# A change to a kernel

A Trainium2 kernel in raw Bass. Each change is traced through the code before it is run; then its result is given, and at the end why.

## The inputs

From the reference program:

~~~python
D_MODEL = 1024
BATCH = 1
SEQ = 512
DEPTH = 2
CHUNK = 64
Q_BLOCK = 128
DSA_Q_BLOCK = 64
ROPE_THETA = 10000.0
HEAD_DIM = 64
LN_EPS = 1e-5
DIFF_HEADS = 4
DIFF_V_DIM = 2 * HEAD_DIM
DSA_HEADS = 8
IDX_HEADS = 4
DSA_TOPK_MAX = 256
IDX_W_SCALE = (IDX_HEADS * HEAD_DIM) ** -0.5
FOX_HEADS = 8
N_BRANCH = 3
BRANCH_WIDTH = 512
N_EXPERTS = 32
N_GROUPS = 4
EXPERTS_PER_GROUP = N_EXPERTS // N_GROUPS
TOP_K = 2
D_EXPERT = 512
MOE_BLOCK = 128
DEEPNORM_ALPHA = (2 * DEPTH) ** 0.25
DEEPNORM_BETA = (8 * DEPTH) ** -0.25
DIFF_QK_WIDTH = DIFF_HEADS * 2 * HEAD_DIM
DIFF_V_WIDTH = DIFF_HEADS * DIFF_V_DIM
DSA_WIDTH = DSA_HEADS * HEAD_DIM
IDX_Q_WIDTH = IDX_HEADS * HEAD_DIM
FOX_WIDTH = FOX_HEADS * HEAD_DIM
IN_SPLITS = (DIFF_QK_WIDTH, DIFF_QK_WIDTH, DIFF_V_WIDTH,
             DSA_WIDTH, DSA_WIDTH, DSA_WIDTH,
             IDX_Q_WIDTH, HEAD_DIM, IDX_HEADS,
             FOX_WIDTH, FOX_WIDTH, FOX_WIDTH, FOX_HEADS,
             N_BRANCH * D_MODEL)
def setup_inputs(seed: int = 0) -> dict:
    key = jax.random.key(seed)
    ks = jax.random.split(key, 20)
    def nrm(k, shape, scale):
        return jax.random.normal(k, shape, jnp.float32) * scale
    x = nrm(ks[0], (BATCH, SEQ, D_MODEL), 1.0)
    offset = jax.random.randint(ks[1], (BATCH, 1), 0, SEQ, dtype=jnp.int32)
    positions = offset + jnp.arange(SEQ, dtype=jnp.int32)[None, :]
    return {
        'x': x,
        'positions': positions,
        'ln_in_g': 1.0 + nrm(ks[2], (D_MODEL,), 0.02),
        'ln_in_b': nrm(ks[3], (D_MODEL,), 0.02),
        'w_in': nrm(ks[4], (DEPTH, D_MODEL, IN_WIDTH), D_MODEL ** -0.5),
        'b_forget': 3.0 + nrm(ks[5], (DEPTH, FOX_HEADS), 0.5),
        'diff_lam': nrm(ks[6], (DEPTH, 4, HEAD_DIM), 0.1),
        'diff_norm_g': 1.0 + nrm(ks[7], (DEPTH, DIFF_V_DIM), 0.02),
        'w_br': nrm(ks[8], (DEPTH, N_BRANCH, BRANCH_WIDTH, D_MODEL),
                    BRANCH_WIDTH ** -0.5 * DEEPNORM_BETA),
        'w_o': nrm(ks[9], (DEPTH, D_MODEL, D_MODEL), D_MODEL ** -0.5 * DEEPNORM_BETA),
        'ln1_g': 1.0 + nrm(ks[10], (DEPTH, D_MODEL), 0.02),
        'ln1_b': nrm(ks[11], (DEPTH, D_MODEL), 0.02),
        'w_router': nrm(ks[12], (D_MODEL, N_EXPERTS), D_MODEL ** -0.5),
        'b_router': nrm(ks[13], (N_EXPERTS,), 0.01),
        'w_gate': nrm(ks[14], (DEPTH, N_EXPERTS, D_MODEL, D_EXPERT), D_MODEL ** -0.5),
        'w_up': nrm(ks[15], (DEPTH, N_EXPERTS, D_MODEL, D_EXPERT), D_MODEL ** -0.5),
        'w_down': nrm(ks[16], (DEPTH, N_EXPERTS, D_EXPERT, D_MODEL),
                      D_EXPERT ** -0.5 * DEEPNORM_BETA),
        'ln2_g': 1.0 + nrm(ks[17], (DEPTH, D_MODEL), 0.02),
        'ln2_b': nrm(ks[18], (DEPTH, D_MODEL), 0.02),
    }
def setup_inputs(seed=0):
    import zlib
    import numpy as np
    out = dict(_drawn_inputs(seed))
    spreads = {}
    factors = {'diff_norm_g': 3.552}
    for name, (base, spread) in spreads.items():
        noise = np.random.default_rng([zlib.crc32(name.encode()), seed]).standard_normal(out[name].shape)
        drawn = base * np.exp(spread * noise) if base else spread * noise
        out[name] = __import__('jax').numpy.asarray(drawn.astype(out[name].dtype))
    for name, factor in factors.items():
        out[name] = (out[name] * factor).astype(out[name].dtype)
    return out
~~~

## The kernel

This version passes the check below. Parts that the changes do not touch are left out, as marked.

~~~python
import math
from contextlib import ExitStack
import numpy as np
import concourse.bass as bass
from concourse import mybir
ALU = mybir.AluOpType
ACT = mybir.ActivationFunctionType
AX = mybir.AxisListType
F32 = mybir.dt.float32
BF16 = mybir.dt.bfloat16
I32 = mybir.dt.int32
F32R = mybir.dt.float32r
U32 = mybir.dt.uint32
P = 128
T = 512
NT = T // P
D = 1024
KD = D // P
DEPTH = 2
HD = 64
CHUNK = 64
EPS = 1e-5
ALPHA = (2 * DEPTH) ** 0.25
SCALE = HD ** -0.5
NEG = -1e30
TAKEN = -3e38
TOPK = 128
NEXP = 32
NGRP = 4
EPG = NEXP // NGRP
DE = 512
FE = DE // P
BW = 512
KB = BW // P
IDX_H = 4
W_IN = 8012
COL = dict(dq=0, dk=512, dv=1024, sq=1536, sk=2048, sv=2560, iq=3072, ik=3328, iw=3392,
           fq=3396, fk=3908, fv=4420, ff=4932, g=4940)
BRANCHES = ("f", "d", "s")
WBR = dict(d=0, s=1, f=2)
PAIRS = 4
NSTEP = PAIRS * NT
Q_ORDER = (0, 3, 1, 2)
CAP = 64
# ... lines 45 to 54 stand in the diff
MAGIC = 12582912.0
PI_LO = 3.1415925
C1, C2 = 6.28125, 0.0019350051879882812
C3 = 2 * math.pi - C1 - C2
class Signal:
    def __init__(self, book, name, sem, turns=NTURN):
        self.book, self.sem, self.turns = book, sem, turns
        self.total = book.totals.setdefault(name, dict(pre=0, layer=0, pair=0, tail=0, post=0, over=0))
        self.marks = book.marks.setdefault(name, {})
        self.n = dict.fromkeys(self.total, 0)
        book.live[name] = self.n
    def tick(self, key=None, by=1):
        s = self.book.scope
        self.n[s] += by
        if key is not None:
            self.marks[key] = (s, self.n[s])
        return by
    def value(self, s, n, l, i):
        c = self.total
        layer = c["layer"] + self.turns * c["pair"] + c["tail"]
        if s == "pre":
            return n
        if s == "over":
            return i * c["over"] + (c["pre"] + n)
        if s == "layer":
            return l * layer + (c["pre"] + n)
        if s == "pair":
            return l * layer + i * c["pair"] + (c["pre"] + c["layer"] + n)
        if s == "tail":
            return l * layer + (c["pre"] + c["layer"] + self.turns * c["pair"] + n)
        return c["pre"] + DEPTH * layer + n
    def at(self, key, l=0, i=NTURN - 1):
        s, n = self.marks.get(key, ("pre", 0))
        return self.value(s, n, l, i)
    def start(self, l=0, i=0):
        return self.value(self.book.scope if self.book.scope == "pair" else "layer", 0, l, i)
    def now(self, l=0, i=NTURN - 1):
        return self.value(self.book.scope, self.n[self.book.scope], l, i)
class Book:
    def __init__(self):
        self.totals, self.marks, self.live, self.where, self.scope = {}, {}, {}, {}, "pre"
    def close(self):
        same = self.totals == self.live
        self.totals, self.live = {k: dict(v) for k, v in self.live.items()}, {}
        return same
class Bank:
    def __init__(self, book, b, tensor, full, read):
        self.t = tensor
        self.full = Signal(book, f"bank{b}", full)
        self.read = read
def trunk(nc, book, ins, out):
    (x, positions, ln_in_g, ln_in_b, w_in, b_forget, diff_lam, diff_norm_g, w_br, w_o, ln1_g, ln1_b,
     w_router, b_router, w_gate, w_up, w_down, ln2_g, ln2_b,
     c_f32, c_bf16, c_lam) = ins
    C = CAP
    x_rows = nc.dram_tensor("x_rows", [NBLK * C, D], F32).ap()
    y_rows = nc.dram_tensor("y_rows", [NBLK * C, D], F32).ap()
    with ExitStack() as ctx:
        def sb(name, shape, dt=F32):
            return ctx.enter_context(nc.sbuf_tensor(name, shape, dt))
        def signal(name, turns=NTURN):
            return Signal(book, name, ctx.enter_context(nc.semaphore(name)), turns)
        ps = ctx.enter_context(nc.psum_tensor("ps", [P, 8, 512], F32))
# ... lines 118 to 126 stand in the diff
        cb = sb("cb", [P, 5 * P + 8], BF16)
        ident, perm = (cf[:, i * P:(i + 1) * P] for i in range(2))
        iota_e = cf[:, 2 * P:2 * P + NEXP]
        iota_g = cf[:, 2 * P + NEXP:2 * P + 2 * NEXP]
        c0 = 2 * P + 2 * NEXP
        inv_freq, sign_half, m_half = cf[:, c0:c0 + 1], cf[:, c0 + 1:c0 + 2], cf[:, c0 + 2:c0 + 3]
        pick = cb[0:CROWS, 5 * P:5 * P + 8]
        identb, chunk_mask, causal_mask, tri, ones = (cb[:, i * P:(i + 1) * P] for i in range(5))
        zeros = sb("zeros", [P, NEXP])
        WRW = KD * NEXP + P - NEXP
        wr_hi, wr_lo = sb("wr_hi", [P, WRW], F32R), sb("wr_lo", [P, WRW], F32R)
        br = sb("br", [P, NEXP])
        b_f = sb("b_f", [P, 1])
        lamw = sb("lamw", [P, 8])
        laminit = sb("laminit", [P, 2])
        norm_g = sb("norm_g", [P, P])
        iw = sb("iw", [P, NT, IDX_H])
        small = sb("small", [P, 36])
        stats = sb("stats", [P, NT, 2, 6])
        moments = sb("moments", [P, NT, 2])
        rstd = sb("rstd", [P, NT])
        scr = sb("scr", [P, 18176])
        qT = scr[:, 0:2048].rearrange("p (b t) -> p b t", t=T)
        kT = scr[:, 2048:4096].rearrange("p (b t) -> p b t", t=T)
        v = scr[:, 4096:6144].rearrange("p (b t) -> p b t", t=T)
        yT = scr[:, 6144:10240].rearrange("p (b t) -> p b t", t=T)
        iqT = scr[:, 6144:7168].rearrange("p (b t) -> p b t", t=T)
        ikT = scr[:, 7168:7680]
        oT = scr[:, 10240:12288].rearrange("p (b t) -> p b t", t=T)
        pbuf = scr[:, 12288:14336].rearrange("p (n j k) -> p n j k", n=2, j=2)
        z = [scr[:, 12288:12800], scr[:, 12800:13312]]
        r1, r2 = scr[:, 13312:13824], scr[:, 13824:14336]
        gate = [scr[:, 12288:12800], scr[:, 12800:13312]]
        prod = scr[:, 13312:13824]
        ptb = scr[:, 14336:16384].rearrange("p (n w) -> p n w", n=2)
        wr = scr[:, 14336:14336 + KD * NEXP]
        relu = [scr[:, 14336:14848], scr[:, 14848:15360]]
        ffx, ffe = scr[0:8, 15360:15872], scr[0:8, 15872:16384]
        lamv = scr[:, 7680:7936].rearrange("p (a d) -> p a d", d=HD)
        score3 = sb("score3", [P, T])
        score = {1: scr[:, 7936:8192], 2: scr[:, 9216:9600], 3: score3[:, :]}
        zero_row = scr[:, 8192:9216]
        cT, c_rest = scr[0:8, 10240:10752], scr[0:8, 10752:11264]
        c_part = scr[0:8, 11264:11520].bitcast(BF16)
        c_parts = scr[0:CROWS, 9728:9984].bitcast(BF16)
        keep = scr[:, 16384:17152].bitcast(BF16)
# ... lines 173 to 180 stand in the diff
        hid = [scr[C:2 * C, 12288 + n * DE:12288 + (n + 1) * DE] for n in range(2)]
        hidT = [scr[:, 13312 + n * FE * C:13312 + (n + 1) * FE * C].rearrange("p (k c) -> p k c", c=C) for n in range(2)]
        RT = 14336
        affT = scr[0:NEXP, 12288:12800]
        iwT = scr[0:IDX_H, 5120:5632]
        aff = scr[:, RT:RT + 128].rearrange("p (t e) -> p t e", e=NEXP)
        sel = scr[:, RT + 128:RT + 256].rearrange("p (t e) -> p t e", e=NEXP)
        srt = scr[:, RT + 256:RT + 384].rearrange("p (g e) -> p g e", e=EPG)
        gsc = scr[:, RT + 384:RT + 416].rearrange("p (t g) -> p t g", g=8)
        gtop = scr[:, RT + 416:RT + 448].rearrange("p (t g) -> p t g", g=8)
        gidx = scr[:, RT + 448:RT + 480].bitcast(U32).rearrange("p (t g) -> p t g", g=8)
        gidf = scr[:, RT + 480:RT + 484]
        etop = scr[:, RT + 484:RT + 516].rearrange("p (t g) -> p t g", g=8)
        eidx = scr[:, RT + 516:RT + 548].bitcast(U32).rearrange("p (t g) -> p t g", g=8)
        eidf = scr[:, RT + 548:RT + 556].rearrange("p (k t) -> p k t", k=2)
        hot = scr[:, RT + 560:RT + 816].rearrange("p (k t e) -> p k t e", k=2, e=NEXP)
        both = scr[:, RT + 816:RT + 880].bitcast(BF16).rearrange("p (t e) -> p t e", e=NEXP)
        gm = scr[:, RT + 944:RT + 1072].rearrange("p (t e) -> p t e", e=NEXP)
        tmp = scr[:, RT + 1072:RT + 1200].rearrange("p (t e) -> p t e", e=NEXP)
        cum = scr[:, RT + 1200:RT + 1232]
        ovc = scr[:, RT + 1232:RT + 1264]
        base = scr[:, RT + 1264:RT + 1296]
        k8 = [scr[:, RT + 1296 + 8 * i:RT + 1304 + 8 * i].rearrange("p (k t) -> p k t", k=2) for i in range(8)]
        wts, rank, quo, bas, slotf, r8a, r8b, wsum = k8
        slot = scr[:, RT + 1360:RT + 1368].bitcast(U32).rearrange("p (k t) -> p k t", k=2)
        ovt = scr[0:1, RT + 1368:RT + 1368 + NOV * NEXP].rearrange("p (j e) -> p j e", e=NEXP)
        schedf = scr[0:1, RT + 1368 + NOV * NEXP:RT + 1368 + NOV * NEXP + 1 + NOV]
        wts_keep = sb("wts_keep", [P, 2, NT])
        slot_keep = sb("slot_keep", [P, 2, NT], U32)
        sched = sb("sched", [1, 1 + NOV], I32)
        neg_max = [small[:, 0:2], small[:, 2:4]]
        psum_row = [small[:, 4:6], small[:, 6:8]]
        rcp = [small[:, 8:10], small[:, 10:12]]
        rcl = [small[:, 12:13], small[:, 13:14]]
        ssq = [small[:, 14:15], small[:, 15:16]]
        rms = [small[:, 16:17], small[:, 17:18]]
        rms_t = [small[:, 18:19], small[:, 19:20]]
        top8 = small[:, 24:32]
        lameps = small[:, 32:36]
        neg_lam = lamw[:, 0:1]
        gscale = lamw[:, 1:2]
        const_land = signal("const_land")
        idle = ctx.enter_context(nc.semaphore("idle"))
# ... lines 224 to 229 left out
        land = [signal(f"land{s}", NTURN - 1) for s in range(XRING)]
# ... lines 231 to 240 left out
        iwT_ready = signal("iwT_ready")
        rstd_ready = signal("rstd_ready")
        h_ready = signal("h_ready")
        angle_ready = signal("angle_ready")
        roped = signal("roped")
        ffe_ready = signal("ffe_ready")
        ffl_ready = signal("ffl_ready")
        lam_prod = signal("lam_prod")
        lam_exp = signal("lam_exp")
        cum_ready = signal("cum_ready")
        keep_ready = signal("keep_ready")
        max_ready = signal("max_ready")
        p_ready = signal("p_ready")
        ssq_ready = signal("ssq_ready")
        rms_ready = signal("rms_ready")
        y_ready = signal("y_ready")
        aff_ready = signal("aff_ready")
        hot_ready = signal("hot_ready")
        slot_ready = signal("slot_ready")
        scattered = signal("scattered")
        xin_land = [signal(f"xin_land{n}") for n in range(2)]
        y_stored = [signal(f"y_stored{n}") for n in range(2)]
        ysb_free = [signal(f"ysb_free{n}") for n in range(2)]
        got_land = [signal(f"got_land{t}") for t in range(NT)]
        got_used = signal("got_used")
        h_scaled = signal("h_scaled")
        sched_ready = signal("sched_ready")
        silu_ready = signal("silu_ready")
        over_w = signal("over_w")
        over_x = signal("over_x")
        over_t = signal("over_t")
        over_xT = signal("over_xT")
        over_gu = signal("over_gu")
        over_act = signal("over_act")
        over_h = signal("over_h")
        over_ht = signal("over_ht")
        over_hT = signal("over_hT")
        over_y = signal("over_y")
        over_ye = signal("over_ye")
        over_st = signal("over_st")
        pieces = ["idx"]
        for b in BRANCHES:
            pieces += [b + "q", b + "k", b + "v", b + "g0", b + "g1", b + "br"]
# ... lines 284 to 290 stand in the diff
        idx_cols = ring[:, in_slot["idx"], 0:KD * IDX_W].rearrange("p (k c) -> p k c", c=IDX_W)
        units = [(name, q) for name in pieces if name[1:] != "br" and name[:2] != "wo" for q in range(4)]
        unit_no = {unit: n for n, unit in enumerate(units)}
        def raw_unit(name, q):
            w = cols(in_slot[name])
            if name == "idx":
                return idx_cols[:, :, q * P:(q + 1) * P] if q < 3 else idx_cols[:, :, 352:IDX_W]
            if name[1:] == "v":
                return w[:, 2 * q:2 * q + 2, :]
            return w[:, :, q * P:(q + 1) * P]
        def unit_part(part, name, q):
            k, c = raw_unit(name, q).shape[1:]
            return part[:, unit_no[name, q] % 2, 0:k * c].rearrange("p (k c) -> p k c", c=c)
        def unit_end(name, q):
            if name == "idx":
                return ("iq0", "iq1", "ik", "iwff")[q]
            if name[1:] == "v" and q < 3:
                return None
            if name[1] == "g":
                return ("g", name[0], 4 * int(name[2]) + q)
            return (name, q)
        def wait_unit_used(eng, name, q, l):
            key = unit_end(name, q)
            if key is None:
                eng.wait_ge(unit_used.sem, unit_used.at((name, q), l))
            else:
                b = book.where.get(key, 0)
                eng.wait_ge(bank[b].full.sem, bank[b].full.at(key, l))
        last_reader = {"wo0": ("m", NT - 1, 1), "wo1": ("m", NT - 1, 1)}
# ... lines 320 to 326 stand in the diff
            return Q_ORDER[n % NT]
        def tok(t):
            return slice(t * P, (t + 1) * P)
        with nc.Block() as block:
            def over_load(sp, one, j, b):
                sp.wait_ge(over_y.sem, over_y.value("over", 0, 0, b))
                alone(sp)
                e = sp.value_load(sched[0:1, bass.ds(j + 1, 1)], min_val=0, max_val=NEXP - 1)
                for s, w in enumerate((w_gate, w_up, w_down)):
                    src = w[one, bass.ds(e, 1)].rearrange("o q p c -> p (o q c)")
                    sp.dma_start(ring[:, s, :], src).then_inc(over_w.sem, over_w.tick(by=16))
                sp.wait_ge(over_y.sem, over_y.value("over", 1, 0, b))
                alone(sp)
            def alone(eng):
                eng.sem_inc(idle, 1)
            blocks_before = {}
            def count_blocks(eng):
                blocks_before[eng.engine] = eng.alloc_register("blocks_before_" + eng.engine.name)
                eng.reg_mov(blocks_before[eng.engine], 0)
            def overflow(eng, l, body):
                eng.wait_ge(sched_ready.sem, sched_ready.at("sched", l))
                alone(eng)
                n_over = eng.value_load(sched[0:1, 0:1], min_val=0, max_val=NOV)
                before = eng.snap(blocks_before[eng.engine], min_val=0, max_val=NOV * DEPTH)
                with eng.If(n_over > 0):
                    with eng.Fori(0, NOV) as j:
                        with eng.If(j < n_over):
                            book.scope = "over"
                            body(j, before + j)
                book.scope = "tail"
                eng.reg_add(blocks_before[eng.engine], blocks_before[eng.engine], n_over)
            @block.sync
            def _(sp):
                book.scope = "pre"
                sp.dma_start(r1.bitcast(I32), positions[0].partition_broadcast(P)).then_inc(
                    pos_land.sem, pos_land.tick("all", 16))
                sp.dma_start(cf[:, :], c_f32).then_inc(pos_land.sem, pos_land.tick("all", 16))
                sp.dma_start(h[:, :, :], x[0].rearrange("(t p) d -> p t d", p=P)).then_inc(
                    x_land.sem, x_land.tick("all", 16))
                for src, dst in ((c_bf16, cb[:, :]),
                                 (w_router.rearrange("(k p) e -> p k e", p=P), wr.rearrange("p (k e) -> p k e", e=NEXP)),
                                 (b_router.partition_broadcast(P), br[:, :]),
                                 (ln_in_g.partition_broadcast(P), ln_g),
# ... lines 370 to 372 left out
                with sp.Fori(0, DEPTH) as l:
                    book.scope = "layer"
                    one = bass.ds(l, 1)
                    def multiplied(key, i=NTURN - 1):
                        b = book.where.get(key, 0)
                        sp.wait_ge(bank[b].full.sem, bank[b].full.at(key, l, i))
                        alone(sp)
                    def released(name):
                        if name in last_reader:
                            multiplied(last_reader[name])
                        else:
                            sp.wait_ge(lo_ready.sem, lo_ready.at((name, 3), l))
                            alone(sp)
                    for n, name in enumerate(pieces):
                        s = in_slot[name]
                        if n == RING:
                            sp.wait_ge(h_ready.sem, h_ready.start(l))
                            alone(sp)
                            for src, dst in (
                                    (b_forget[one, :].rearrange("o c -> c o"), b_f[FFT:FFT + 8, :]),
                                    (diff_lam[one].rearrange("o a d -> (o a d)").partition_broadcast(P),
                                     lamv[:, :, :].rearrange("p a d -> p (a d)")),
                                    (c_lam[one, :].rearrange("o c -> (o c)").partition_broadcast(P), laminit[:, :]),
                                    (diff_norm_g[one, :].rearrange("o c -> (o c)").partition_broadcast(P), norm_g[:, :])):
                                sp.dma_start(dst, src).then_inc(small_land.sem, small_land.tick("all", 16))
                        if n >= RING:
                            released(pieces[n - RING])
                        if name == "idx":
                            parts = [(w_in[one, :, COL["iq"]:COL["iw"]].rearrange("o (k p) c -> p (o k) c", p=P),
                                      idx_cols[:, :, 0:320]),
                                     (w_in[one, :, COL["ik"]:COL["iw"] + 32].rearrange("o (k p) c -> p (o k) c", p=P),
                                      idx_cols[:, :, 320:416]),
                                     (w_in[one, :, COL["ff"]:COL["ff"] + 8].rearrange("o (k p) c -> p (o k) c", p=P),
                                      idx_cols[:, :, 416:424])]
                        elif name[1:] == "br":
                            parts = [(w_br[one, WBR[name[0]]].rearrange("o (k p) c -> p (o k) c", p=P), cols(s, KB))]
                        elif name[:2] == "wo":
                            r0 = int(name[2]) * BW
                            parts = [(w_o[one, r0:r0 + BW, :].rearrange("o (k p) c -> p (o k) c", p=P), cols(s, KB))]
                        else:
                            c = COL[name] if name in COL else COL["g"] + WBR[name[0]] * D + int(name[2]) * BW
                            parts = [(w_in[one, :, c:c + BW].rearrange("o (k p) c -> p (o k) c", p=P), cols(s))]
                        for src, dst in parts:
                            sp.dma_start(dst, src).then_inc(land[s].sem, land[s].tick(name, 16))
                    def expert_piece(n, key, e):
                        s, m = expert_slot(n // 3, n % 3), n % 3
                        src = (w_gate, w_up, w_down)[m][one, e].rearrange("o q p c -> p (o q c)")
                        sp.dma_start(slots[s], src).then_inc(land[s].sem, land[s].tick(key, 16))
# ... lines 421 to 427 stand in the diff
                        expert_piece(n, ("first", n), slice(n // 3, n // 3 + 1))
                    with sp.Fori(0, NTURN - 1) as i:
                        book.scope = "pair"
                        for n in range(3 * EPT):
                            used(n, i)
                            after = n + XRING
                            expert_piece(after % (3 * EPT), None, bass.ds(i * EPT + after // 3, 1))
                    book.scope = "tail"
                    for n in range(3 * EPT - XRING):
                        used(n)
                        after = n + XRING
                        e = (NTURN - 1) * EPT + after // 3
                        expert_piece(after, None, slice(e, e + 1))
                    multiplied(("y", EPT - 1))
                    overflow(sp, l, lambda j, b: over_load(sp, one, j, b))
                    sp.wait_ge(got_used.sem, got_used.at(0, l))
                    alone(sp)
            @block.tensor
            def _(pe):
                mm = nc.tensor.matmul
                turn = {"pj": 0, "rope": 0}
                rope_src = {}
                def free(b, l=0, i=0):
                    pe.wait_ge(bank[b].read, bank[b].full.now(l, i))
                def filled(ins, b, key):
                    book.where[key] = b
                    ins.then_inc(bank[b].full.sem, bank[b].full.tick(key))
                def in_sbuf(b, key, l=0, i=NTURN - 1):
                    pe.wait_ge(bank[b].read, bank[b].full.at(key, l, i))
                def transpose_tile(key, t, l=0):
                    pe.wait_ge(h_ready.sem, h_ready.at((key, t), l))
                    for half in range(2):
                        b = 2 * (t % 2) + half
                        free(b, l)
                        for k in range(4):
                            kd = 4 * half + k
                            ins = nc.tensor.transpose(bank[b].t[:, k * P:(k + 1) * P],
                                                      h[:, t, kd * P:(kd + 1) * P], ident)
                        filled(ins, b, (key, t, half))
                def transpose_h(key, l=0):
                    for t in range(NT):
                        transpose_tile(key, t, l)
                def split_product(out, a, b, first, last):
# ... lines 471 to 479 left out
                def project(key, l, name, q, b=None):
# ... lines 481 to 485 left out
                    for k in range(KD):
                        ins = split_product(bank[b].t, w(k), hT(k), k == 0, k == KD - 1)
# ... lines 488 to 506 left out
                def index_logits(l):
# ... lines 508 to 512 left out
                    for k in range(KD):
                        ins = split_product(bank[b].t[0:IDX_W - 352, :], w(k), hT(k), k == 0, k == KD - 1)
# ... lines 515 to 556 left out
                def attention(br, l):
# ... lines 558 to 621 left out
                        filled(nc.tensor.transpose(bank[b].t[:, 0:P], onorm[n % 2], ident), b, ("on", n))
                    for n in range(NSTEP + 4):
                        if n < NSTEP:
                            scores(n)
                        if 2 <= n < NSTEP + 2:
                            turn_probs(n - 2)
                        if 3 <= n < NSTEP + 3:
# ... lines 629 to 631 left out
                def gated_output(br, l):
                    for n in (NSTEP - 2, NSTEP - 1):
# ... lines 634 to 637 left out
                    for c in range(KD):
# ... lines 639 to 645 left out
                def output(l):
# ... lines 647 to 649 left out
                    for t in range(NT):
                        for half in range(2):
                            b = 4 + (2 * t + half) % 4
                            free(b, l)
                            for k in range(KD):
                                w = cols(in_slot["wo0" if k < KB else "wo1"], KB)
                                ins = mm(bank[b].t, yT[:, k, tok(t)], w[:, k % KB, half * 512:(half + 1) * 512],
                                         start=(k == 0), stop=(k == KD - 1))
# ... lines 658 to 665 left out
                def route(l):
                    transposed("ln1", l)
                    free(4, l)
                    for k in range(KD):
                        ins = split_product(bank[4].t, [part[:, k * NEXP:k * NEXP + P] for part in (wr_hi, wr_lo)], hT(k),
                                            k == 0, k == KD - 1)
# ... lines 672 to 687 left out
                def turn_rows(n, b):
                    for k in range(KD):
                        ins = nc.tensor.transpose(bank[b].t[:, k * C:(k + 1) * C], xin[n][:, k * P:(k + 1) * P],
                                                  ident[0:C, 0:C])
                    return ins
                def gate_up(n, slots, b):
                    wg, wu = cols(slots[0]), cols(slots[1])
                    for k in range(KD):
                        mm(bank[b].t[0:C, :], xT[n][:, k, :], wg[:, k, :], start=(k == 0), stop=(k == KD - 1))
                        ins = mm(bank[b].t[C:2 * C, :], xT[n][:, k, :], wu[:, k, :], start=(k == 0),
                                 stop=(k == KD - 1))
                    return ins
                def turn_hidden(n, b):
                    for f in range(FE):
                        ins = nc.tensor.transpose(bank[b].t[:, f * C:(f + 1) * C], hid[n][:, f * P:(f + 1) * P],
                                                  ident[C:2 * C, C:2 * C])
                    return ins
                def down(n, s, b):
                    w = cols(s, FE)
                    for f in range(FE):
                        for half in range(2):
                            ins = mm(bank[b].t[half * C:(half + 1) * C, :], hidT[n][:, f, :],
# ... lines 710 to 717 left out
                def expert_turn(l, i):
                    def piece_landed(e, m):
                        s, n = expert_slot(e, m), 3 * e + m
                        pe.wait_ge(land[s].sem, land[s].at(("first", n % XRING), l) + i * land[s].total["pair"]
                                   + 16 * (n // XRING))
                        return s
                    for e in range(EPT):
                        n = e % 2
                        free(n, l, i)
                        slots = [piece_landed(e, m) for m in range(2)]
                        free(2 + 2 * n, l, i)
                        filled(gate_up(n, slots, 2 + 2 * n), 2 + 2 * n, ("gu", e))
# ... lines 730 to 782 left out
            def _(act):
# ... lines 784 to 817 left out
                def take_projections(br, l):
                    if br != "f":
                        for c in (KD - 2, KD - 1):
# ... lines 821 to 839 left out
                def attention(br, l):
                    for n in range(NSTEP + 4):
                        if n < NSTEP:
# ... lines 843 to 852 left out
                        if 2 <= n < NSTEP + 2:
# ... lines 854 to 859 left out
                        if 3 <= n < NSTEP + 3:
# ... lines 861 to 873 left out
                def gates(br, l):
                    first = unit_no[br + "g0", 0]
                    for c in range(KD):
# ... lines 877 to 882 left out
                    split_to(units[min(first + KD + 1, len(units) - 1)], l)
# ... lines 884 to 889 left out
                nc.scalar.activation(wr_hi[:, 0:KD * NEXP], wr, ACT.Copy).then_inc(wr_hi_ready.sem, wr_hi_ready.tick("wr"))
                count_blocks(act)
                with act.Fori(0, DEPTH) as l:
# ... lines 893 to 895 left out
                    act.wait_ge(dve_seq.sem, dve_seq.at("trig"))
                    split[0] = 0
                    for n, key in enumerate(("iq0", "iq1", "ik")):
                        split_to(("idx", n + 1), l)
                        take_z(key, l)
                    split_to(("fq", 1), l)
                    m = 0
                    for t in range(1, NT):
                        for hd in range(IDX_H):
                            filled(hd, ("logit", t, hd), l)
                            if m >= 2:
                                act.wait_ge(dve_seq.sem, dve_seq.at(("weighed", m - 2), l))
                            nc.scalar.activation(relu[m % 2][:, 0:width(t)], bank[hd].t[:, 0:width(t)],
                                                 ACT.Relu).then_inc(bank[hd].read, 1)
                            m += 1
                    act.wait_ge(lam_prod.sem, lam_prod.at("lam", l))
                    nc.scalar.activation(lamw[:, 4:6], lamw[:, 2:4], ACT.Exp).then_inc(lam_exp.sem, lam_exp.tick("lam"))
                    act.wait_ge(ffe_ready.sem, ffe_ready.at("ffe", l))
                    nc.scalar.activation(ffe, ffe, ACT.Exp).then_inc(act_seq.sem, act_seq.tick())
                    act.wait_ge(act_seq.sem, act_seq.now(l))
                    nc.scalar.activation(ffe, ffe, ACT.Ln, bias=1.0).then_inc(ffl_ready.sem, ffl_ready.tick("ffl"))
                    for br_ in BRANCHES:
                        take_projections(br_, l)
                        attention(br_, l)
                        gates(br_, l)
                    take_hT("ln1", l)
                    filled(4, "router", l)
                    nc.scalar.activation(affT, bank[4].t[0:NEXP, :], ACT.Sigmoid).then_inc(
                        bank[4].read, 1)
                    act.wait_ge(scattered.sem, scattered.at("all", l))
                    nc.scalar.activation(h[:, :, :], h[:, :, :], ACT.Copy, scale=ALPHA).then_inc(
                        h_scaled.sem, h_scaled.tick("h"))
                    with act.Fori(0, NTURN) as i:
                        book.scope = "pair"
                        def silu(e):
                            n = e % 2
                            b = 2 + 2 * n
                            filled(b, ("gu", e), l, i)
                            nc.scalar.activation(act_g[n], bank[b].t[0:C, :], ACT.Silu).then_inc(
                                silu_ready.sem, silu_ready.tick(("silu", e)))
                        def y_out(e):
                            n = e % 2
                            filled(6 + n, ("y", e), l, i)
                            if e < 2:
                                act.wait_ge(ysb_free[n].sem, ysb_free[n].start(l, i))
                            else:
                                act.wait_ge(y_stored[n].sem, y_stored[n].start(l, i) + 32)
                            copy(ysb[n], 6 + n, bank[6 + n].t)
                        for e in range(EPT):
                            silu(e)
                            y_out(e)
                    book.scope = "tail"
                    def over_silu(j, b):
                        act.wait_ge(over_gu.sem, over_gu.value("over", 1, 0, b))
                        nc.scalar.activation(act_g[0], bank[2].t[0:C, :], ACT.Silu).then_inc(
                            over_act.sem, over_act.tick())
                    overflow(act, l, over_silu)
                    take_hT("ln2", l)
            @block.vector
            def _(dve):
                V = nc.vector
                split = [0]
                def link(ins, l=0, i=NTURN - 1, key=None):
                    ins.then_inc(dve_seq.sem, dve_seq.tick(key))
                    dve.wait_ge(dve_seq.sem, dve_seq.now(l, i))
                def filled(b, key, l=0, i=NTURN - 1):
                    dve.wait_ge(bank[b].full.sem, bank[b].full.at(key, l, i))
                def in_sbuf(b, key, l=0, i=NTURN - 1):
                    dve.wait_ge(bank[b].read, bank[b].full.at(key, l, i))
                def split_to(last, l):
                    while split[0] <= unit_no[last]:
                        name, q = units[split[0]]
                        dve.wait_ge(hi_ready.sem, hi_ready.at((name, q), l))
                        V.tensor_tensor(unit_part(w_lo, name, q), raw_unit(name, q),
                                        unit_part(w_hi, name, q).bitcast(F32), ALU.subtract).then_inc(
                            lo_ready.sem, lo_ready.tick((name, q)))
                        split[0] += 1
                def take_hT(key, t, l):
                    for half in range(2):
                        b = 2 * (t % 2) + half
                        dst = slice(4 * half, 4 * half + 4), tok(t)
                        dve.wait_ge(hT_hi_ready.sem, hT_hi_ready.at((key, t, half), l))
                        V.tensor_tensor(hT_lo[:, dst[0], dst[1]], bank[b].t.rearrange("p (k c) -> p k c", c=P),
                                        hT_hi[:, dst[0], dst[1]].bitcast(F32), ALU.subtract).then_inc(bank[b].read, 1)
                def layer_norm(key, l, source):
                    def moments_of(t):
                        source(t)
                        for half in range(2):
                            ins = V.bn_stats(stats[:, t, half, :], h[:, t, half * 512:(half + 1) * 512])
                            ins.then_inc(dve_seq.sem, dve_seq.tick())
                        dve.wait_ge(dve_seq.sem, dve_seq.now(l))
                        alone(dve)
                        V.bn_aggr(moments[:, t, :], stats[:, t, :, :]).then_inc(
                            moments_ready.sem, moments_ready.tick((key, t)))
# ... lines 990 to 1065 left out
                def attention(br, l):
# ... lines 1067 to 1102 left out
                    for n in range(NSTEP + 3):
                        if n < NSTEP:
                            row_max(n)
                        if 1 <= n < NSTEP + 1:
                            normalise(n - 1)
                        if br != "d" and 2 <= n < NSTEP + 2:
# ... lines 1109 to 1111 left out
                def gated_sum(br, l):
# ... lines 1113 to 1115 left out
                    for c in range(KD):
# ... lines 1117 to 1129 left out
                    split_to(units[min(first + KD + 1, len(units) - 1)], l)
# ... lines 1131 to 1140 left out
                def route(l):
# ... lines 1142 to 1207 left out
                    L(V.tensor_scalar(ovc, cum, float(C), None, ALU.is_gt))
                    L(V.tensor_scalar(quo, rank, float(C), None, ALU.is_ge))
                    N(V.tensor_copy(r8b, quo))
                    for q in range(2, OVQ + 1):
                        N(V.scalar_tensor_tensor(ovc, cum, float(q * C), ovc, ALU.is_gt, ALU.add))
                        L(V.scalar_tensor_tensor(quo, rank, float(q * C), quo, ALU.is_ge, ALU.add))
# ... lines 1214 to 1226 left out
                    L(V.scalar_tensor_tensor(slotf, quo, -float(C), rank, ALU.mult, ALU.add))
                    L(V.scalar_tensor_tensor(slotf, r8a, float(C), slotf, ALU.mult, ALU.add))
# ... lines 1229 to 1264 left out
                V.tensor_tensor(wr_lo[:, 0:KD * NEXP], wr, wr_hi[:, 0:KD * NEXP].bitcast(F32), ALU.subtract).then_inc(
                    wr_ready.sem, wr_ready.tick("wr"))
                for part in (wr_hi, wr_lo):
                    V.memset(part[:, KD * NEXP:WRW].bitcast(F32), 0.0).then_inc(wr_ready.sem, wr_ready.tick("wr"))
# ... lines 1269 to 1272 left out
                with dve.Fori(0, DEPTH) as l:
# ... lines 1274 to 1314 left out
                    def rows(e, i=0):
                        n = e % 2
                        filled(n, ("x", e), l, i)
                        V.tensor_copy(xT[n], bank[n].t.rearrange("p (k c) -> p k c", c=C)).then_inc(bank[n].read, 1)
                    rows(0)
                    with dve.Fori(0, NTURN) as i:
                        book.scope = "pair"
                        def hidden(e):
# ... lines 1323 to 1325 left out
                            V.tensor_tensor(hid[n], act_g[n], bank[b].t[C:2 * C, :], ALU.mult).then_inc(bank[b].read, 1)
                        def hidden_T(e):
# ... lines 1328 to 1330 left out
                            V.tensor_copy(hidT[n], bank[b].t[:, 0:FE * C].rearrange("p (k c) -> p k c", c=C)).then_inc(
                                bank[b].read, 1)
                        for e in range(EPT):
# ... lines 1334 to 1337 left out
                    for n in range(2):
                        dve.wait_ge(y_stored[n].sem, y_stored[n].at("y", l))
                    def over_block(j, b):
                        dve.wait_ge(over_t.sem, over_t.value("over", 1, 0, b))
                        V.tensor_copy(xT[0], bank[0].t.rearrange("p (k c) -> p k c", c=C)).then_inc(
                            over_xT.sem, over_xT.tick())
                        dve.wait_ge(over_act.sem, over_act.value("over", 1, 0, b))
                        V.tensor_tensor(hid[0], act_g[0], bank[2].t[C:2 * C, :], ALU.mult).then_inc(
                            over_h.sem, over_h.tick())
                        dve.wait_ge(over_ht.sem, over_ht.value("over", 1, 0, b))
                        V.tensor_copy(hidT[0], bank[3].t[:, 0:FE * C].rearrange("p (k c) -> p k c", c=C)).then_inc(
                            over_hT.sem, over_hT.tick())
                        dve.wait_ge(over_y.sem, over_y.value("over", 1, 0, b))
                        V.tensor_copy(ysb[0], bank[6].t).then_inc(over_ye.sem, over_ye.tick())
# ... lines 1352 to 1354 left out
            def _(pool):
# ... lines 1356 to 1370 left out
                def load_rows(l, n, blk, i=NTURN - 1):
                    pool.dma_start(xin[n], x_rows[blk, :]).then_inc(xin_land[n].sem, xin_land[n].tick("x", 16))
                def store_rows(n, blk, sig, key=None):
                    for half in range(2):
                        pool.dma_start(y_rows[blk, half * 512:(half + 1) * 512], ysb[n][half * C:(half + 1) * C, :]
# ... lines 1376 to 1385 left out
                pool.wait_ge(land[RING - 1].sem, land[RING - 1].at(pieces[RING - 1]))
# ... lines 1387 to 1389 left out
                for dst in (x_rows, y_rows[NEXP * C:, :]):
# ... lines 1391 to 1398 left out
                with pool.Fori(0, DEPTH) as l:
                    book.scope = "layer"
                    for n in range(NSTEP):
# ... lines 1402 to 1409 left out
                    for n in (NSTEP - 2, NSTEP - 1):
# ... lines 1411 to 1429 left out
                    load_rows(l, 0, slice(0, C))
                    load_rows(l, 1, slice(C, 2 * C))
                    with pool.Fori(0, NTURN) as i:
                        book.scope = "pair"
                        def next_rows(e):
# ... lines 1435 to 1437 left out
                            load_rows(l, e % 2, bass.ds((i * EPT + e + 2) * C, C), i)
                        def store(e):
# ... lines 1440 to 1442 left out
                            store_rows(n, bass.ds((i * EPT + e) * C, C), y_stored[n], "y")
                        next_rows(0)
                        for e in range(EPT):
                            if e + 1 < EPT:
                                next_rows(e + 1)
                            store(e)
                        for n in range(2):
                            pool.wait_ge(y_stored[n].sem, y_stored[n].now(l, i))
# ... lines 1451 to 1455 left out
                    pool.wait_ge(bank[0].full.sem, bank[0].full.at(("x", EPT), l))
                    alone(pool)
                    def over_rows(j, b):
                        pool.dma_start(xin[0], x_rows[bass.ds(j * C + NEXP * C, C), :]).then_inc(
# ... lines 1460 to 1462 left out
                        store_rows(0, bass.ds(j * C + NEXP * C, C), over_st)
# ... lines 1464 to 1466 left out
                    for n in range(2):
                        pool.wait_ge(y_stored[n].sem, y_stored[n].now(l))
# ... lines 1469 to 1526 left out
~~~

## The check

Each version is built for the chip and then run in the instruction-level simulator with its race detector on. The run must end, and the outputs must be finite and agree with the reference within bounds. A version can fail by a data race, a semaphore race, a deadlock, NaN or inf, wrong values, a read of memory that it has not written, or a refusal by the build. The simulator fills memory that was never written with NaN and refuses most reads of bytes that still belong to an earlier tile.

## Change 1, to the kernel above

~~~diff
--- before.py
+++ after.py
@@ -45,10 +45,10 @@
 NOV = (2 * T - 1) // CAP
 OVQ = (T - 1) // CAP
 NBLK = NEXP + NOV
-EPT = 4
+EPT = 8
 NTURN = NEXP // EPT
 RING = 4
-XRING = RING + 2
+XRING = RING + 4
 PIECE = 4096
 CROWS = 72
 UNIT = PIECE // 4
@@ -118,9 +118,11 @@
         bank = [Bank(book, b, ps[:, b, :], ctx.enter_context(nc.semaphore(f"bank{b}_full")),
                      ctx.enter_context(nc.semaphore(f"bank{b}_read"))) for b in range(8)]
         h = sb("h", [P, NT, D])
-        with nc.sbuf_tensor("xslot", [P, XRING - RING, PIECE], F32) as xslot:
+        with nc.sbuf_tensor("xslot", [P, 2, PIECE], F32) as xslot:
             pass
         hT_hi, hT_lo = sb("hT_hi", [P, KD, T], F32R), sb("hT_lo", [P, KD, T], F32R)
+        with nc.sbuf_tensor("wslot", [P, PIECE], F32) as wslot:
+            pass
         w_hi, w_lo = sb("w_hi", [P, 2, UNIT], F32R), sb("w_lo", [P, 2, UNIT], F32R)
         ring = sb("ring", [P, RING, PIECE])
         cf = sb("cf", [P, 2 * P + NEXP * 2 + 3])
@@ -173,8 +175,8 @@
         cos, sin = scr[:, 17152:17664], scr[:, 17664:18176]
         onorm = [score3[:, 0:P], score3[:, P:2 * P]]
         ln_g, ln_b = scr[:, 4096:5120], scr[:, 5120:6144]
-        xin = [scr[0:C, 0:1024], scr[0:C, 1024:2048]]
-        ysb = [scr[:, 2048 + n * 512:2560 + n * 512] for n in range(2)]
+        xin = [scr[0:C, 7424:8448], scr[0:C, 8448:9472]]
+        ysb = [scr[:, 9472:9984], scr[:, 16640:17152]]
         got = [[scr[:, 6144 + (2 * t + k) * 1024:6144 + (2 * t + k + 1) * 1024] for k in range(2)] for t in range(NT)]
         xT = [scr[:, 10240 + n * KD * C:10240 + (n + 1) * KD * C].rearrange("p (k c) -> p k c", c=C) for n in range(2)]
         act_g = [scr[C:2 * C, 11264 + n * DE:11264 + (n + 1) * DE] for n in range(2)]
@@ -284,7 +286,7 @@
         pieces += ["wo0", "wo1"]
         in_slot = {name: n % RING for n, name in enumerate(pieces)}
         slots = [ring[:, s, :] for s in range(RING)]
-        slots += [xslot[:, s, :] for s in range(XRING - RING)]
+        slots += [xslot[:, 0, :], xslot[:, 1, :], scr[:, 0:PIECE], wslot[:, :]]
         def cols(slot, k0=KD):
             return slots[slot].rearrange("p (k c) -> p k c", k=k0)
         IDX_W, IWT, FFT = 424, 32, 64
@@ -320,7 +322,7 @@
         for b in BRANCHES:
             last_reader[b + "br"] = ("br", b, KD - 1)
         def expert_slot(e, m):
-            return (1, 2, 3, 0, 4, 5)[(3 * e + m) % XRING]
+            return (6, 1, 7, 2, 3, 0, 4, 5)[(3 * e + m) % XRING]
         def width(t):
             return (t + 1) * P
         def tile_of(n):
@@ -421,7 +423,11 @@
                     def used(n, i=NTURN - 1):
                         multiplied(("y", n // 3) if n % 3 == 2 else ("gu", n // 3), i)
                     for n in range(XRING):
-                        if n < RING:
+                        if expert_slot(n // 3, n % 3) == 6:
+                            multiplied(("o", "s", NSTEP - 1))
+                        elif expert_slot(n // 3, n % 3) == 7:
+                            multiplied(("g", "s", KD - 1))
+                        elif expert_slot(n // 3, n % 3) < RING:
                             released([p_ for p_ in pieces if in_slot[p_] == expert_slot(n // 3, n % 3)][-1])
                         else:
                             multiplied("router")
~~~

### Trace

**Step 1, the hunks.**
- `EPT` 4→8, so `NTURN` goes 8→4. `XRING` 6→8, so there are two more `land` signals and slots.
- `xslot` gets a literal size of 2. `wslot` is a released allocation placed just before `w_hi`/`w_lo`.
- `xin` moves from scr 0:2048 to 7424:9472 (rows 0:64). `ysb` moves from 2048:3072 to 9472:9984 and 16640:17152.
- `slots` gains index 6 (`scr[:, 0:PIECE]`) and index 7 (`wslot`).
- `expert_slot` gets an eight-entry order.
- The first loads wait on `("o","s",NSTEP-1)` for slot 6 and `("g","s",KD-1)` for slot 7.

**Step 2, space and aliasing.** `xslot` is 2·4096·4 = 32768 bytes per partition, and `hT_hi` plus `hT_lo` are 2·16384 = 32768, so the released bytes are covered as before. `wslot` is 16384 bytes. `w_hi` and `w_lo` are 2·1024·4 = 8192 each, 16384 together. Total SBUF does not grow.

**Step 3, piece indexing.** A turn has 24 pieces over 8 slots, so each slot gets three per turn. Expert 0 uses 6, 1, 7; expert 1 uses 2, 3, 0; expert 2 uses 4, 5, 6. In `piece_landed`, `land` grows by 48 per turn, and `16 * (n // XRING)` adds 0, 16 or 32. For n=0, i=0 the wait is the mark of `("first",0)`; for n=8 it is that plus 16; for n=23, i=3 it is the mark of `("first",7)` plus 144 plus 32. The producer issues one first load per slot, three per turn in `NTURN - 1` = 3 turns, and two in the tail (16 pieces): 1+9+2 = 12 = 4·3. The counts agree.

Reloads follow `used(n, i)`, which waits for the last matmul of piece n, and `after = n + 8` has the same slot. No piece overwrites an unread one.

**Step 4, first loads of slots 6 and 7.** Does slot 6 overwrite live data? scr 0:4096 is `qT` and `kT`. The branches run f, d, s, so the last readers are the s scores, issued before the last s output product. The wait on `("o","s",NSTEP-1)` covers them if that key is marked; the marking line is left out. Slot 7 covers `w_hi`/`w_lo`. The last unit is `sg1`, quarter 3, whose key from `unit_end` is `("g","s",7)`, exactly `("g","s",KD-1)`. Its matmul is the last PE read of those bytes. The next layer's splits follow ACT's ln2 work, hence the expert products.

Can the SP wait block? The release order is o, `sg1` split, g, `sbr`, `wo0`, `wo1`, router. This follows PE progress, and all 21 pieces are already issued before the first expert load. No cycle shows.

**Step 5, the moved buffers.** `xin` at 7424:9472 lies in `yT` (6144:10240), last read by the `("m",3,1)` product. Routing, scatter and row loads come after ln1, which depends on that product. `ysb[0]` is also in `yT`, and `ysb[1]` is in `keep` (16384:17152), dead after the s branch; `cos` starts at 17152, just past it. `got` spans 6144:14336 and now covers `xin` and `ysb[0]`, but gathers must follow the stores to `y_rows`, and pool waits for both `y_stored` totals at turn end. The overflow block's waits are partly left out; its stores also have to land before any gather. `xin`, `ysb` and slot 6 do not overlap each other.

**Step 6, the `ysb` ring with eight experts.** Which waits assume four experts? ACT's `y_out` has `if e < 2: act.wait_ge(ysb_free[n].sem, ...)`, otherwise `act.wait_ge(y_stored[n].sem, y_stored[n].start(l, i) + 32)`. Each `store_rows` issues two DMAs of 16, so 32 per store.

With `EPT` 4 and n=0, e=0 uses `ysb_free`, and e=2 needs the store of e=0, i.e. +32, which is right. With `EPT` 8, i=0:
- e=2: waits +32, store 0 complete. Correct.
- e=4: needs store 2 complete, i.e. +64, but waits +32, already met at e=2.
- e=6: needs +96, waits +32.
- e=3, 5, 7 on `ysb[1]` repeat this: 5 and 7 are short.

So at e=4 `copy(ysb[0], 6, bank[6].t)` may write 9472:9984 while the DMAs of store 2 still read it.

**Step 7, could another path order them?** `filled(6, ("y",4))` shows that the PE finished y 4. PE may refill bank 6 once ACT's own copy of y 2 has read it; this says nothing about the DMA out of `ysb[0]`. Through `xin`: pool's program is next_rows(3), store(2), next_rows(4), store(3). Row 4 is loaded by next_rows(2) and row 5 by next_rows(3), both before store(2). The Trainium skill's page on DMA bandwidth and descriptors says that completion is not FIFO per issuing engine and that the completion semaphore is the ordering available.

The printed waits on `y_stored` are ACT's, pool's at turn end and after overflow, and DVE's in the tail; none stands between store 2 and copy 4. The lines inside `next_rows` and `store` are partly left out, but `y_out`'s own wait is printed whole. The suspicion stands: a write against an in-flight DMA read, on e=4 to 7 of each turn.

**Step 8, is it a semaphore race instead?** The increments of store 4 can be in flight with those of store 2. The turn-end wait needs all 128, and the +32 wait can only be met by store 0, since store 2 follows the copy of e=2. No wait is ambiguous; the fault is in the data.

**Step 9, other places tied to the expert count.** `in_sbuf`-style buffers `xT`, `hid` and `hidT` use e % 2 with bank marks keyed per expert, so those printed scale. `bass.ds((i * EPT + e + 2) * C, C)` scales too. Bank signals count turns through `NTURN`. With two more semaphores the count is not shown to exceed the 256 on the core, of which some are reserved. Operands of the new slots start at partition 0 with all 128 rows, and reads match the passing ring's form.

**Step 10, weighing.** The slot rotation, aliasing and release waits hold as far as printed. The constant `+ 32` in `y_out` is sized for two rounds of `ysb` per turn, and the change makes four. The forecast is that the detector reports a data race between ACT's write of `ysb[0]` for expert 4 and pool's store of expert 2, in the first layer's first turn. Wrong values would come only if timing made the overlap real, so the race ranks first.

Verdict before the run: it fails with a data race (chance of passing: 5 in 100).

### Result

The version failed with a data race.

~~~text
RaceCondition: Single-core race (core 0)
WRITE(scr) without proper synchronization with prior op READ(scr) that updates y_stored0 to 48, but this WRITE only waited on y_stored0 >= 32. The prior op is SDMA packets on SWDGE queue 0 (qPoolDynamic) engines 0,1,2,3,4,5,6,7,8,9,10,11,12,13,14,15 (#26 on engine 0).
Prior Instruction I-10521 :  PL DMACopy out=[dt.float32@y_rows_set:R[Pool_tmp_10433][[1024, 64], [1, 512]], R64[Pool_bcreg1_lo:Pool_bcreg1_hi]] in=[dt.float32@scr_set+9472:[[18176, 64], [1, 512]], R64[Pool_bcreg1_lo:Pool_bcreg1_hi]] queue=qPoolDynamic mode=Copy oob_is_err=True cce_op=AluOpType.bypass single_packet=False ant_dge_precooked=False  update:S[y_stored0]+=16
Current Instruction I-6813 : ACT Activation wait:S[y_stored0]>=R[Activation_tmp_6794] out=[dt.float32@scr_set+9472:[[18176, 128], [1, 512]]] in=[dt.float32@ps_set+3072:[[4096, 128], [1, 512]], 0, 1, 0] func=ActivationFunctionType.Copy  update:S[bank6_read]++1
~~~

## Trying a fix

Step 6 found this. In `y_stored0` to 48, the 48 is the first half of expert 2's store, reading scr+9472, which is `ysb[0]`. The 32 is the constant in `y_out`, met by expert 0's store. `EPT = 8` exposes it; the wait must grow by 32 per reuse, on both buffers.

~~~diff
--- before.py
+++ after.py
@@ -946,5 +946,5 @@
                                 act.wait_ge(ysb_free[n].sem, ysb_free[n].start(l, i))
                             else:
-                                act.wait_ge(y_stored[n].sem, y_stored[n].start(l, i) + 32)
+                                act.wait_ge(y_stored[n].sem, y_stored[n].start(l, i) + 32 * (e // 2))
                             copy(ysb[n], 6 + n, bank[6 + n].t)
                         for e in range(EPT):
~~~

The added counts are now 32, 64 and 96 for experts 2, 4 and 6, and the same for 3, 5 and 7, so each copy follows both halves of the previous store from its buffer. The next store follows the copy, so its increments come after the wait, and nothing circular appears. Space is unchanged. The remaining risk is a second fault behind this one: the "o" key, or a constant in the left-out lines of `next_rows`, `store` or the PE turn. Chance of passing: 77 in 100.

The patched version passed the check.

The pass confirms that a count growing by 32 per reuse removes the reported race and that no further fault shows in the simulator; the patched version was not run on a chip. The patch cures the fault and adds no more order than the buffer needs. It gives up only the unsafe overlap and keeps all of the change. The printed code shows no other place to mend. The run did not test the change's other hunks one by one.

## Why change 1 failed

The rule is that a compute write to a buffer must wait, directly or through another engine's signal, until every DMA that still reads the old contents has finished, so here the count awaited on `y_stored` has to include the latest store from that buffer, not merely the first of the turn.

The DMA page of the Trainium skill says that only the full increment shows that a DMA has finished, so a chip could store expert 4's rows in place of expert 2's (not run).

With `EPT = 4` each `ysb` was used twice in a turn. The second use needed exactly one finished store, which the constant supplied.

The trace in hindsight. The forecast was right, and step 6 decided it: "e=4: needs store 2 complete, i.e. +64, but waits +32". Step 7 rightly finds no other printed order, and step 8's 128 per turn is four stores of 32. The order in step 7 (`next_rows(3)`, `store(2)`, `next_rows(4)`) and the 12 loads per slot in step 3 recount correctly. Steps 4, 5 and 7 rested partly on left-out lines: the marking of `("o","s",NSTEP-1)`, the overflow waits and the bodies of `next_rows` and `store`. The patched version passed with the rotation, the moved buffers and the slot 6 wait unchanged, so the simulator had no objection to them. The possible second fault, an unmarked key, gave no failure there.

To carry over. When a change raises how many times a loop body reuses a double buffer, recompute each wait inside the body that adds a constant to a count taken at the start of the trip. The needed count must grow with every reuse of the same buffer.
